# A change to a kernel

A Trainium2 kernel in raw Bass. Each change is traced through the code before it is run; then its result is given, and at the end why.

## The inputs

From the reference program:

~~~python
D_MODEL = 1024
BATCH = 1
SEQ = 1024
DEPTH = 2
DEC_BATCH = 8
DEC_SEQ = 8
PAST_LEN = 256
PAGE_SIZE = 128
N_A_LAYERS = DEPTH // 2
N_B_LAYERS = DEPTH - N_A_LAYERS
D_FF = 4 * D_MODEL
EPS = 1e-6
A_HEADS = 8
A_DK = D_MODEL // A_HEADS
A_DV = D_MODEL // A_HEADS
A_QK_W = A_HEADS * A_DK
A_V_W = A_HEADS * A_DV
A_CONV = 4
A_CHUNK = 64
A_CONV_W = 2 * A_QK_W + A_V_W
A_IN_W = A_CONV_W + A_V_W + 2 * A_HEADS
B_HEADS = 8
B_HD = D_MODEL // (2 * B_HEADS)
B_QK_W = B_HEADS * 2 * B_HD
B_V_W = B_HEADS * 2 * B_HD
ROPE_THETA = 500000.0
ROT_DIM = B_HD // 4
Q_BLOCK = 128
kernel_name = "yoco_gdn_diffattn_step"
~~~

The reference program's inputs, by name, type and shape:

~~~text
x_prompt: float32 [1, 1024, 1024]
x_sample: float32 [8, 8, 1024]
cache_k: float32 [20, 128, 8, 2, 64]
cache_v: float32 [20, 128, 8, 128]
page_table: int32 [8, 2]
state_delta: float32 [1, 8, 8, 128, 128]
state_conv: float32 [1, 8, 3, 3072]
ln_mix: float32 [2, 1024]
ln_mlp: float32 [2, 1024]
w_up: float32 [2, 1024, 4096]
w_down: float32 [2, 4096, 1024]
w_in_a: float32 [1, 1024, 4112]
conv_a: float32 [1, 4, 3072]
a_log: float32 [1, 8]
dt_bias: float32 [1, 8]
o_norm_a: float32 [1, 128]
w_out_a: float32 [1, 1024, 1024]
ln_kv: float32 [1024]
w_kv: float32 [1024, 2048]
k_norm: float32 [64]
w_q_b: float32 [1, 1024, 1024]
q_norm_b: float32 [1, 64]
lam_q1: float32 [1, 64]
lam_k1: float32 [1, 64]
lam_q2: float32 [1, 64]
lam_k2: float32 [1, 64]
subln_b: float32 [1, 128]
w_out_b: float32 [1, 1024, 1024]
~~~

## The kernel

This version passes the check below. Parts that the changes do not touch are left out, as marked.

~~~python
import math
import numpy as np
import concourse.bass as bass
from concourse import mybir
F32 = mybir.dt.float32
F32R = mybir.dt.float32r
BF16 = mybir.dt.bfloat16
I32 = mybir.dt.int32
ALU = mybir.AluOpType
ACT = mybir.ActivationFunctionType
AX = mybir.AxisListType
ds = bass.ds
P = 128
D = 1024
KC = D // P
SEQ = 1024
NB, NQ = 8, 8
NS = NB * NQ
# ... lines 19 to 24 stand in the diff
EPS = 1e-6
TAPS = 4
CONVW = 3 * D
U = SEQ // P + 1
UW = U * P
NG = 3
GW = 3 * P
LV = 7
HB = P // 2
B_HD = 64
ROT = B_HD // 4
THETA = 500000.0
PAST = 256
PAGE = 128
NPG = PAST // PAGE
LAM_INIT = 0.8 - 0.6 * math.exp(-0.3)
NEG = -1e30
def causal_mask():
    j, i = np.arange(P)[:, None], np.arange(P)[None, :]
    prompt = (i >= j).astype(np.float32)
    sample = ((i >= j) & (i // NQ == j // NQ)).astype(np.float32)
    return np.stack([prompt, prompt, prompt, sample], 1)
def level_masks():
    j, i = (np.arange(P) % HB)[:, None], np.arange(HB)[None, :]
    out = []
# ... lines 50 to 54 left out
def rope_tables():
    pos = np.concatenate([np.arange(SEQ), np.tile(PAST + np.arange(NQ), NB), np.zeros(TP - T)]).astype(np.float32)
# ... lines 57 to 59 left out
    for m in range(2):
        for half in range(2):
            r = slice(m * B_HD + half * ROT // 2, m * B_HD + (half + 1) * ROT // 2)
# ... lines 63 to 74 left out
        self.sem, self.per = nc.alloc_semaphore(name), per
# ... lines 76 to 87 left out
def program(nc, x_prompt, x_sample, cache_k, cache_v, page_table, state_delta, state_conv,
# ... lines 89 to 111 left out
    RSTD = mem.tensor("rstd", [P, TP])
    IDENT = mem.tensor("ident", [P, P])
    ONES = mem.tensor("ones", [P, P])
# ... lines 115 to 121 left out
    PS = nc.alloc_psum_tensor("ps", [P, 8, 512], F32)
# ... lines 123 to 127 left out
    def load_slab(sp, s, src, wide=False):
        dst = RAW[s.slot][:, :, :]
        if wide:
            dst = dst.rearrange("p (k a) c -> p k (a c)", a=2)
        sp.wait_ge(w_lo.sem, w_lo.at(s.n - 2))
        sp.dma_start(dst, src).then_inc(w_dma[s.slot], 16)
    def scale_slab(pool, s, g):
        pool.wait_ge(w_dma[s.slot], 16 * s.half + 16)
        if g is None:
            pool.sem_inc(w_scaled.sem, 1)
            return
        nc.gpsimd.tensor_tensor(RAW[s.slot][:, :, :], RAW[s.slot][:, :, :],
                                gain(g).unsqueeze(2).to_broadcast([P, KC, P]), ALU.mult).then_inc(w_scaled.sem, 1)
    def hi_slab(act, s):
        act.wait_ge(w_scaled.sem, w_scaled.at(s.n))
        act.wait_ge(w_used.sem, w_used.at(s.n - 2))
        nc.scalar.activation(WH[s.slot][:, :, :], RAW[s.slot][:, :, :], ACT.Copy).then_inc(w_hi.sem, 1)
    def lo_slab(dve, s):
        dve.wait_ge(w_hi.sem, w_hi.at(s.n))
        nc.vector.tensor_tensor(WL[s.slot][:, :, :], RAW[s.slot][:, :, :], WH[s.slot][:, :, :].bitcast(F32),
                                ALU.subtract).then_inc(w_lo.sem, 1)
    def slab_products(s, bank, xh, xl, ks, chunks, cols=None, first=True, last=True):
        for k in ks:
            for t, (w, x) in enumerate(((WH, xh), (WH, xl), (WL, xh))):
# ... lines 152 to 158 stand in the diff
        return PS[:, b:b + 3, 0:GRP]
    def grouped(ap):
        return ap.rearrange("p (g c) -> p g c", g=3)
    block_cm = nc.Block()
    block_stack = block_cm.__enter__()
    mem = Region(work_at)
    XIN = [mem.tensor(f"x_in{i}", [P, D]) for i in range(4)]
    PROWS = mem.tensor("param_rows", [44, P])
    CROWS = mem.tensor("conv_rows", [TAPS * 3 * H, P])
    SROWS = mem.tensor("state_conv_rows", [NB * (TAPS - 1), CONVW])
    LROW = mem.tensor("lam_row", [1, 2, 2, B_HD])
    LPROD = mem.tensor("lam_prod", [1, 2, B_HD])
    LSC = mem.tensor("lam_scalars", [1, 8])
    SSC = mem.tensor("sum_sq_token", [P, U])
    DIAG = [mem.tensor(f"diag{i}", [P, P]) for i in range(2)]
    SQ0 = mem.tensor("sq_token", [P, D])
    keep = Region(top - 12288)
    INC = keep.tensor("inc", [P, 4, P])
    LMASK = keep.tensor("level_masks", [P, LV, HB])
    BM = keep.tensor("batch_mask", [NS, NB])
    SCT = keep.tensor("state_conv_t", [P, 3, H, NB, TAPS - 1])
    HSA = keep.tensor("head_scalars_all", [P, H, 6, U])
    HS = keep.tensor("head_scalars", [P, 6, U])
    E8A = keep.tensor("sample_decay_all", [P, H, NB])
# ... lines 183 to 206 left out
    def start_sync(sp):
# ... lines 208 to 211 left out
        for t in range(U):
            if t == 4:
                const(ONES[:, :], np.ones((P, P), np.float32), "c_ones")
# ... lines 215 to 219 left out
                for m in range(2):
                    c = slice(m * B_HD, (m + 1) * B_HD)
# ... lines 222 to 236 left out
    def start_tensor(pe):
# ... lines 238 to 256 left out
        nc.tensor.matmul(PS[:, 3, 0:2], ONES[0:1, :], LSC[:, 4:6], start=True, stop=True).then_inc(l_pe.sem, 1)
# ... lines 258 to 262 left out
    def sum_bcast(pe, t):
        pe.wait_ge(t_dg.sem, t_dg.at(t))
        w = tile_width(t)
        nc.tensor.matmul(PS[:, t // 4, (t % 4) * P:(t % 4) * P + w], ONES[0:w, :], DIAG[t % 2][0:w, 0:w],
# ... lines 267 to 269 left out
    def start_scalar(act):
# ... lines 271 to 273 left out
            act.wait_ge(x_in[t % 4], 16 * (t // 4 + 1))
            if t == 0:
                act.wait_ge(pads.sem, pads.at(0))
            act.wait_ge(t_ss.sem, t_ss.at(t - 1))
            nc.scalar.activation(SQ0[0:w, :], XIN[t % 4][0:w, :], ACT.Square,
                                 accum_out=SSC[0:w, t:t + 1]).then_inc(t_ss.sem, 1)
            act.wait_ge(t_tr.sem, t_tr.at(t))
            b = 4 + 2 * (t % 2)
            for half in range(2):
                ins = nc.scalar.activation(XH[:, 4 * half:4 * half + 4, t * P:t * P + w],
                                           PS[:, b + half, :].rearrange("p (k c) -> p k c", k=4)[:, :, 0:w], ACT.Copy)
            ins.then_inc(t_hi.sem, 1)
        act.wait_ge(s_tr.sem, s_tr.at(0))
        nc.scalar.activation(PAR[:, :], PS[:, 3, 0:44], ACT.Copy).then_inc(s_cp.sem, 1)
        act.wait_ge(s_tr.sem, s_tr.at(1))
        nc.scalar.activation(CW[:, :, :, :].rearrange("p a b c -> p (a b c)"), PS[:, 3, 0:96], ACT.Copy).then_inc(s_cp.sem, 1)
        act.wait_ge(l_dv.sem, l_dv.at(1))
        nc.scalar.activation(LSC[:, 2:4], LSC[:, 0:2], ACT.Exp).then_inc(l_ac.sem, 1)
        act.wait_ge(l_pe.sem, l_pe.at(0))
        nc.scalar.activation(LAM[:, :], PS[:, 3, 0:2], ACT.Copy).then_inc(s_cp.sem, 1)
        act.wait_ge(s_tr.sem, s_tr.at(2))
        nc.scalar.activation(SCT[:, :, :, :, :].rearrange("p s h b w -> p (s h b w)").rearrange("p (k c) -> p k c", k=2),
                             PS[:, 4:6, 0:288], ACT.Copy).then_inc(s_cp.sem, 1)
    def start_vector(dve):
        nc.vector.memset(XH[:, :, T:TP].bitcast(F32), 0.0)
# ... lines 299 to 304 stand in the diff
            w = tile_width(t)
            dve.wait_ge(t_ss.sem, t_ss.at(t))
            dve.wait_ge(t_bc.sem, t_bc.at(t - 2))
            nc.vector.tensor_scalar(DIAG[t % 2][0:w, 0:w], IDENT[0:w, 0:w], SSC[0:w, t:t + 1], None,
                                    ALU.mult).then_inc(t_dg.sem, 1)
            dve.wait_ge(t_hi.sem, t_hi.at(t))
            b = 4 + 2 * (t % 2)
            for half in range(2):
                c = (slice(None), slice(4 * half, 4 * half + 4), slice(t * P, t * P + w))
                ins = nc.vector.tensor_tensor(XL[c], PS[:, b + half, :].rearrange("p (k c) -> p k c", k=4)[:, :, 0:w],
                                              XH[c].bitcast(F32), ALU.subtract)
            ins.then_inc(t_lo.sem, 1)
        dve.wait_ge(r_in, 16 * N_ROWS)
        nc.vector.tensor_tensor(LPROD[:, :, :], LROW[:, :, 0, :], LROW[:, :, 1, :], ALU.mult).then_inc(l_dv.sem, 1)
        dve.wait_ge(l_dv.sem, l_dv.at(0))
        nc.vector.tensor_reduce(LSC[:, 0:2], LPROD[:, :, :], AX.X, ALU.add).then_inc(l_dv.sem, 1)
        dve.wait_ge(l_ac.sem, l_ac.at(0))
        nc.vector.tensor_tensor(LSC[:, 6:7], LSC[:, 3:4], LSC[:, 2:3], ALU.subtract).then_inc(l_dv.sem, 1)
        dve.wait_ge(l_dv.sem, l_dv.at(2))
        for c, sign in ((4, 1.0), (5, -1.0)):
            nc.vector.tensor_scalar(LSC[:, c:c + 1], LSC[:, 6:7], -LAM_INIT, sign, ALU.add, ALU.mult).then_inc(l_dv.sem, 1)
    mem = Region(work_at)
    RP = [mem.tensor(f"conv_in_prompt{i}", [P, TAPS - 1 + SEQ]) for i in range(2)]
    RS = [mem.tensor(f"conv_in_sample{i}", [P, NB, TAPS - 1 + NQ]) for i in range(2)]
    QKV = [mem.tensor(f"{n}_t", [P, UW]) for n in "qkv"]
# ... lines 330 to 376 left out
    g_act = Steps(nc, "gate_scalar")
    g_dve = Steps(nc, "gate_vector")
    g_bf = Steps(nc, "gate_features")
    def gates_sync(sp):
        sp.wait_ge(t_dg.sem, t_dg.at(U - 1))
        sp.wait_ge(s_cp.sem, s_cp.at(3))
        end = 4 * D + 2 * H
        sp.dma_start(WBR[:, :, :], w_in_a[0, :, end - P:end].rearrange("(k p) c -> p k c", p=P)).then_inc(gp, 16)
        sp.dma_start(ADT[:, 0, :], a_log[0, :].partition_broadcast(P)).then_inc(gp, 16)
        sp.dma_start(ADT[:, 1, :], dt_bias[0, :].partition_broadcast(P)).then_inc(gp, 16)
        bo = np.kron(np.eye(P // NQ), np.ones((NQ, NQ))).astype(np.float32)
        sp.dma_start(BO8[:, :], nc.inline_tensor(bo, "c_batch_ones").ap()).then_inc(gp, 16)
        bm = np.zeros((P, NB), np.float32)
        bm[:NS] = np.repeat(np.eye(NB, dtype=np.float32), NQ, 0)
        sp.dma_start(BMF[:, :], nc.inline_tensor(bm, "c_batch_mask").ap()).then_inc(gp, 16)
    def gates_gpsimd(pool):
        pool.wait_ge(s_cp.sem, s_cp.at(0))
        pool.wait_ge(gp, 80)
        nc.gpsimd.tensor_tensor(WBR[:, :, :], WBR[:, :, :],
                                gain(G_MIX0).unsqueeze(2).to_broadcast([P, KC, P]), ALU.mult).then_inc(g_pool.sem, 1)
    def gates_tensor(pe):
        pe.wait_ge(g_dve.sem, g_dve.at(0))
        pe.wait_ge(t_lo.sem, t_lo.at(U - 1))
        pe.wait_ge(s_cp.sem, s_cp.at(3))
# ... lines 401 to 407 stand in the diff
        pe.wait_ge(n_ln.sem, n_ln.at(1))
        for u in range(U):
            w = tile_width(u)
            mm = nc.tensor.transpose(PS[0:w, u // 3, (u % 3) * P:(u % 3 + 1) * P], BAF[:, u * P:u * P + w],
                                     IDENT[:, :])
        mm.then_inc(g_pe.sem, 1)
        pe.wait_ge(g_dve.sem, g_dve.at(10))
        for u in range(U):
            nc.tensor.matmul(PS[:, 5, u * H:(u + 1) * H], INC[:, 0 if u < U - 1 else 3, :], HSA[:, :, 0, u],
                             start=True, stop=True)
        for u in range(U):
            nc.tensor.matmul(PS[:, 6, u * H:(u + 1) * H], ONES[:, :] if u < U - 1 else BO8[:, :], HSA[:, :, 0, u],
                             start=True, stop=True)
        pe.wait_ge(g_dve.sem, g_dve.at(11))
        nc.tensor.matmul(PS[:, 7, 0:H * NB], ONES[:, :], GZ[:, :, :].rearrange("p h b -> p (h b)"),
                         start=True, stop=True).then_inc(g_pe.sem, 1)
    def gates_scalar(act):
        act.wait_ge(g_pool.sem, g_pool.at(0))
        nc.scalar.activation(WBH[:, :, :], WBR[:, :, :], ACT.Copy).then_inc(g_act.sem, 1)
        act.wait_ge(t_bc.sem, t_bc.at(U - 1))
        nc.scalar.activation(RSTD[:, 0:SEQ].rearrange("p (a c) -> p a c", a=2), PS[:, 0:2, :], ACT.Ln,
                             scale=1.0 / D, bias=EPS).then_inc(n_ln.sem, 1)
        nc.scalar.activation(RSTD[:, SEQ:T], PS[:, 2, 0:NS], ACT.Ln, scale=1.0 / D, bias=EPS).then_inc(n_ln.sem, 1)
        act.wait_ge(n_ln.sem, n_ln.at(1))
        nc.scalar.activation(RSTD[:, 0:T], RSTD[:, 0:T], ACT.Exp, scale=-0.5).then_inc(n_rs.sem, 1)
        act.wait_ge(g_dve.sem, g_dve.at(4))
        nc.scalar.activation(GT[0][:, :, :], GT[0][:, :, :], ACT.Exp, scale=-1.0).then_inc(g_act.sem, 1)
        nc.scalar.activation(GT[2][:, :, :], GT[1][:, :, :], ACT.Abs).then_inc(g_act.sem, 1)
        act.wait_ge(g_act.sem, g_act.at(2))
        nc.scalar.activation(GT[2][:, :, :], GT[2][:, :, :], ACT.Exp, scale=-1.0).then_inc(g_act.sem, 1)
        act.wait_ge(g_act.sem, g_act.at(3))
        nc.scalar.activation(GT[2][:, :, :], GT[2][:, :, :], ACT.Ln, bias=1.0).then_inc(g_act.sem, 1)
        nc.scalar.activation(ADT[:, 0, :], ADT[:, 0, :], ACT.Exp).then_inc(g_act.sem, 1)
        act.wait_ge(g_dve.sem, g_dve.at(13))
        nc.scalar.activation(GT[0][:, :, :], HSA[:, :, 2, :], ACT.Exp).then_inc(g_act.sem, 1)
        nc.scalar.activation(HSA[:, :, 4, :], GT[3][:, :, :], ACT.Exp).then_inc(g_act.sem, 1)
        nc.scalar.activation(HSA[:, :, 5, :], PS[:, 6, 0:U * H].rearrange("p (u h) -> p h u", h=H),
                             ACT.Exp).then_inc(g_act.sem, 1)
        nc.scalar.activation(E8A[:, :, :], PS[:, 7, 0:H * NB].rearrange("p (h b) -> p h b", b=NB),
                             ACT.Exp).then_inc(g_act.sem, 1)
    def gates_vector(dve):
# ... lines 449 to 460 left out
        nc.vector.tensor_tensor(grouped(BAF[:, :]), banks(4), grouped(RSTD[:, :]), ALU.mult).then_inc(g_bf.sem, 1)
# ... lines 462 to 489 left out
        for i in range(3):
            nc.vector.memset(QKV[i][:, T:UW], 0.0)
        step(nc.vector.memset(QD[:, T:UW], 0.0))
# ... lines 493 to 540 left out
    def cols(u, n=1):
        return slice(u * P, (u + n) * P)
# ... lines 543 to 546 left out
    def b3(bank, n=3):
        return PS[:, bank, 0:n * P].rearrange("p (u c) -> p u c", u=n)
    def in_slab(g, s):
        return Slab(4 * g + s) if isinstance(g, int) else Slab(4 + s, 4, g - 1)
    def half_rows(v):
        return slice(v * HB, (v + 1) * HB)
    def hcols(x, n=1):
        return slice(x * HB, (x + n) * HB)
# ... lines 555 to 582 left out
    def pe_norm(pe, steps, sq, ln, i, c):
# ... lines 584 to 589 left out
        nc.tensor.matmul(PS[:, b, 0:GRP], ONES[:, :], SQ[:, c * GRP:(c + 1) * GRP],
# ... lines 591 to 715 left out
        mm = nc.tensor.matmul(PS[:, 3, 0:NS], VB[:, last, :], UI[:, last, 0:NS], start=False, stop=True,
                              skip_group_check=True)
# ... lines 718 to 728 left out
        mm = nc.tensor.matmul(PS[:, 3, 0:NS], U8[:, :], ATT[0:NS, last, 0:NS], start=False, stop=True,
                              skip_group_check=True)
# ... lines 731 to 787 left out
    def act_norm(act, sq, pe_s, ln, i, src, scale):
        nc.scalar.activation(SQ[:, :], src, ACT.Square).then_inc(sq.sem, 1)
        for c in range(3):
            act.wait_ge(pe_s.sem, pe_s.at(i, c + 1))
            nc.scalar.activation(RN[:, c * GRP:(c + 1) * GRP], PS[:, 6 + c % 2, 0:GRP], ACT.Ln,
                                 scale=scale, bias=EPS).then_inc(ln.sem, 1)
        act.wait_ge(ln.sem, ln.at(i, 3))
        nc.scalar.activation(RN[:, :], RN[:, :], ACT.Exp, scale=-0.5).then_inc(ln.sem, 1)
    def silu(act, g, s):
        if s < 3:
            act.wait_ge(a_cv.sem, a_cv.at(3 * g + s))
            nc.scalar.activation(QKV[s][:, 0:T], QKV[s][:, 0:T], ACT.Silu).then_inc(a_si.sem, 1)
# ... lines 800 to 803 left out
    def delta_main_scalar(act, h):
        act.wait_ge(d_pu.sem, d_pu.at(h, 0))
        for G in range(NG):
            act.wait_ge(d_pg.sem, d_pg.at(h, G + 1))
            act.wait_ge(d_df.sem, d_df.at(h, G + 1))
            nc.scalar.activation(DT[:, G * GW:(G + 1) * GW], DT[:, G * GW:(G + 1) * GW], ACT.Exp).then_inc(d_ex.sem, 1)
            nc.scalar.activation(EC[:, G * GW:(G + 1) * GW], PS[:, G, 0:GW], ACT.Exp).then_inc(d_ex.sem, 1)
        for r in range(NR):
# ... lines 812 to 818 left out
            rows = slice(0, P) if L < LV - 1 else half_rows(1)
# ... lines 820 to 825 left out
        for G in range(NG):
            act.wait_ge(d_pw.sem, d_pw.at(h, G + 1))
            act.wait_ge(d_py.sem, d_py.at(h))
            nc.scalar.activation(g3(WT, G), b3(G), ACT.Copy, scale=-1.0).then_inc(d_wc.sem, 1)
# ... lines 830 to 891 left out
    def delta_main_vector(dve, h):
# ... lines 893 to 902 left out
        for G in range(NG):
            c = slice(G * GW, (G + 1) * GW)
# ... lines 905 to 951 left out
    def state_vector(dve, h, t):
# ... lines 953 to 963 left out
        for half in range(2):
            b = slice(4 * half, 4 * half + 4)
            nc.vector.tensor_tensor(SB8[:, b, :], SB8[:, b, :], PS[:, 5 - half, :].rearrange("p (b c) -> p b c", b=4),
                                    ALU.add).then_inc(d_st.sem, 1)
    def conv_tap(dve, h, g, s, w):
# ... lines 969 to 976 left out
        for out, src in ((QKV[s][:, 0:SEQ], RP[s % 2][:, w:w + SEQ]),
                         (QKV[s][:, SEQ:T].rearrange("p (b q) -> p b q", b=NB), RS[s % 2][:, :, w:w + NQ])):
# ... lines 979 to 983 left out
    def evacuate(dve, g, s):
        n = in_slab(g, s).n
        dve.wait_ge(w_used.sem, w_used.at(n))
        if s == 3:
            dve.wait_ge(o_mu.sem, o_mu.at(g - 1))
            nc.vector.tensor_tensor(grouped(ZS[:, :]), banks(0), grouped(RSTD[:, :]), ALU.mult).then_inc(a_ev.sem, 2)
# ... lines 990 to 997 left out
        nc.vector.tensor_tensor(p[:, o:o + 2 * GRP].rearrange("p (g c) -> p g c", g=2), PS[:, 0:2, 0:GRP],
                                RSTD[:, 0:2 * GRP].rearrange("p (g c) -> p g c", g=2), ALU.mult)
        r = SEQ - 2 * GRP
        nc.vector.tensor_tensor(p[:, o + 2 * GRP:o + SEQ], PS[:, 2, 0:r], RSTD[:, 2 * GRP:SEQ], ALU.mult)
        nc.vector.tensor_tensor(q[:, :, o:o + NQ], PS[:, 2, r:r + NS].rearrange("p (b q) -> p b q", b=NB),
                                RSTD[:, SEQ:T].rearrange("p (b q) -> p b q", b=NB), ALU.mult).then_inc(a_ev.sem, 1)
# ... lines 1004 to 1157 left out
    SQA = mem.tensor("sq_sum", [P, TP])
# ... lines 1159 to 1166 left out
    class Proj:
# ... lines 1168 to 1217 left out
        def vector(self, dve):
# ... lines 1219 to 1222 left out
            nc.vector.memset(SQA[:, :], 0.0).then_inc(self.zero.sem, 1)
# ... lines 1224 to 1244 left out
        def gpsimd(self, pool):
            pool.wait_ge(self.zero.sem, self.zero.at(0))
            def body(j, gain_next):
                for s in range(2):
# ... lines 1249 to 1251 left out
                    nc.gpsimd.tensor_tensor(SQA[:, :], SQA[:, :], SQT[:, :], ALU.add).then_inc(self.sums.sem, 1)
# ... lines 1253 to 1256 left out
    class Mlp:
        def __init__(self, name, nb, layer, gain_col, before, next_gain, last):
# ... lines 1259 to 1265 left out
            self.rs = Steps(nc, name + "_rstd", 4)
# ... lines 1267 to 1302 left out
                load_slab(sp, n, w_up[self.layer][:, ds(g * 4 * P + s * P, P)].rearrange("(k p) c -> p k c", p=P))
            else:
                load_slab(sp, n, w_down[self.layer][ds(g * 4 * P, 4 * P), s * 2 * P:(s + 1) * 2 * P].rearrange(
                    "(k p) c -> p k c", p=P), wide=True)
        def first_loads(self, sp):
            for s in range(2):
                self.load(sp, "up", 0, s, Slab(self.nb + s))
        def sync(self, sp):
            def body(part, kind, g, par, s, n, o, op, u, up, d, after):
                if part != "head" or s >= 2:
                    self.load(sp, kind, g, s, n)
            self.run(sp, body)
        def tensor(self, pe):
            def body(part, kind, g, par, s, n, o, op, u, up, d, after):
                first = part == "head" and s == 0
                pe.wait_ge(w_lo.sem, w_lo.at(n.n))
                if kind == "up":
                    pe.wait_ge(self.free.sem, self.free.at(o - 2))
                    for k in range(KC):
                        if first:
                            self.before.x_ready(pe, k)
                        mm = slab_products(n, 3 * op, XH, XL, [k], KC)
                    mm.then_inc(w_used.sem, 1)
                    if first:
                        pe.wait_ge(self.before.sums.sem, self.before.sums.at(KC - 1))
# ... lines 1328 to 1334 stand in the diff
                    pe.wait_ge(self.lo.sem, self.lo.at(4 * g + 3))
                for a in range(2):
                    pe.wait_ge(self.free.sem, self.free.at(o + a - 2))
                    mm = slab_products(n, 3 * ((op + a) % 2), HID[par][0], HID[par][1], range(4), 4,
                                       cols=slice(a * P, (a + 1) * P))
                    mm.then_inc(self.half.sem if a == 0 else w_used.sem, 1)
            self.run(pe, body)
        def scalar(self, act):
            def body(part, kind, g, par, s, n, o, op, u, up, d, after):
                if after != "next" or not self.last:
                    hi_slab(act, Next(n))
                if part == "head" and s == 0:
# ... lines 1347 to 1353 stand in the diff
                if kind == "up":
                    t = TMP[up][:, :]
                    act.wait_ge(self.free.sem, self.free.at(o))
                    nc.scalar.activation(t, t, ACT.Square).then_inc(self.hid.sem, 1)
                    act.wait_ge(self.hid.sem, self.hid.at(u, 1))
                    nc.scalar.activation(HID[par][0][:, s, :], t, ACT.Copy).then_inc(self.hid.sem, 1)
                elif part == "tail" and g == 7 and not self.last:
                    for a in range(2):
                        m = 2 * s + a
                        act.wait_ge(self.free.sem, self.free.at(o + a))
                        nc.scalar.activation(XH[:, m, :], ACC[:, m, :], ACT.Copy).then_inc(self.xh.sem, 1)
                        act.wait_ge(self.sums.sem, self.sums.at(m, 0))
                        nc.scalar.activation(SQT[:, :], ACC[:, m, :], ACT.Square).then_inc(self.sq.sem, 1)
            self.run(act, body)
        def vector(self, dve):
            def body(part, kind, g, par, s, n, o, op, u, up, d, after):
                if after != "next" or not self.last:
                    lo_slab(dve, Next(n))
                if kind == "up":
                    dve.wait_ge(w_used.sem, w_used.at(n.n))
                    if part == "head" and s == 0:
                        dve.wait_ge(self.rs.sem, self.rs.at(0))
                    dve.wait_ge(self.lo.sem, self.lo.at(u - 2))
                    nc.vector.scalar_tensor_tensor(grouped(TMP[up][:, :]), banks(3 * op), 0.0, grouped(RSTD[:, :]),
                                                   ALU.max, ALU.mult).then_inc(self.free.sem, 1)
                    return
                for a in range(2):
                    m = 2 * s + a
# ... lines 1382 to 1389 left out
                    if part == "tail" and g == 7 and not self.last:
                        if m == 0:
                            dve.wait_ge(self.rs.sem, self.rs.at(0))
                            nc.vector.memset(SQA[:, :], 0.0).then_inc(self.zero.sem, 1)
# ... lines 1394 to 1397 left out
        def gpsimd(self, pool):
            def body(part, kind, g, par, s, n, o, op, u, up, d, after):
# ... lines 1400 to 1407 left out
                elif part == "tail" and g == 7 and not self.last:
                    for a in range(2):
# ... lines 1410 to 1413 left out
                        nc.gpsimd.tensor_tensor(SQA[:, :], SQA[:, :], SQT[:, :], ALU.add).then_inc(self.sums.sem, 1)
# ... lines 1415 to 1430 left out
    SIN = mem.tensor("rope_sin", [P, TP])
    kq_at = mem.at
    KQ = [mem.tensor(f"{n}_roped", [P, TP]) for n in "kq"]
    RB = [mem.tensor(f"kqv_raw{i}", [P, TP]) for i in range(2)]
    sq_at = mem.at
    SQB = mem.tensor("kq_squared", [P, TP])
    RNB = mem.tensor("kq_rstd", [P, TP])
    SWS = Region(sq_at).tensor("swapped_sin", [P, TP])
# ... lines 1439 to 1454 left out
    BO64 = mem.tensor("map_ones", [P, P])
    SWAP = mem.tensor("rope_swap", [P, P])
# ... lines 1457 to 1468 left out
    b_rs = Steps(nc, "att_rstd", 4)
# ... lines 1470 to 1476 left out
    b_t1 = Steps(nc, "kq_swapped_sin", 3)
# ... lines 1478 to 1530 left out
    def att_sync(sp):
# ... lines 1532 to 1542 left out
        for dst, a, name in ((COS[:, :], tables[:, 0], "c_cos"), (SIN[:, :], tables[:, 1], "c_sin"),
                             (BO64[:, :], np.kron(np.eye(2), np.ones((B_HD, B_HD))), "c_map_ones"),
                             (SWAP[:, :], rope_swap(), "c_swap"),
# ... lines 1546 to 1563 left out
            else:
                for s in range(2):
                    att_load(sp, j + a, 1 - a, s)
            for n in range(NB * NPG):
                number = page(n)
                if n == 0:
                    sp.wait_ge(b_pt.sem, b_pt.at(h))
                elif n == NB * NPG - 1:
                    sp.wait_ge(b_kc.sem, b_kc.at(h))
                sp.dma_start(CP[:, n, :], cache_v[number, :, ds(h, 1), :].rearrange(
                    "a t b d -> (a t b) d")).then_inc(b_vin, 16)
            cols_h = ds(h * P, P)
            sp.dma_start(k_prompt[0].rearrange("t h m d -> t (h m d)")[:, cols_h].rearrange("(u p) c -> p u c", p=P),
                         KTM[:, 0:NT, :]).then_inc(b_ko, 16)
            sp.dma_start(k_sample.rearrange("b q h m d -> (b q) (h m d)")[:, cols_h], KTM[0:NS, NT, :]).then_inc(b_ko, 16)
            sp.wait_ge(b_vc.sem, b_vc.at(h))
            sp.dma_start(v_prompt[0].rearrange("t h d -> t (h d)")[:, cols_h].rearrange("(u p) c -> p u c", p=P),
                         VT[:, 0:NT, :]).then_inc(b_vo, 16)
            sp.dma_start(v_sample.rearrange("b q h d -> (b q) (h d)")[:, cols_h], VT[0:NS, NT, :]).then_inc(b_vo, 16)
        over_heads(sp, body)
    def map_rows(m):
        return slice(m * B_HD, (m + 1) * B_HD)
    def kq_sums(pe, i):
        for c in range(3):
            if c == 0:
# ... lines 1589 to 1595 stand in the diff
            if c == 0:
# ... lines 1597 to 1603 stand in the diff
    def score_row(i, m):
        b = score_bank(i, m)
        return PS[:, b, 0:(i + 1) * P] if i < 4 else \
            PS[:, b:b + 2, :].rearrange("p b c -> p (b c)")[:, 0:(i + 1) * P]
    def scores(pe, h, i):
        d = slice((i % 4) * P, (i % 4 + 1) * P)
        queries = [KQ[1][map_rows(m), i * P:(i + 1) * P] for m in range(2)]
        for m in range(2):
            if 2 <= i < 4:
                pe.wait_ge(b_ex.sem, b_ex.at(h, 2 * (i - 2) + m + 1))
            elif i >= 4:
                pe.wait_ge(b_ex.sem, b_ex.at(h, 2 * (i - 1) + m + 1))
        for c in range(i // 4 + 1):
            n = min(i * P - 512 * c, 512)
            if n > 0:
                for m in range(2):
                    nc.tensor.matmul(PS[:, score_bank(i, m) + c, 0:n], queries[m],
                                     KQ[0][map_rows(m), 512 * c:512 * c + n], start=True, stop=True)
        for m in range(2):
            nc.tensor.matmul(PS[:, score_bank(i, m) + i // 4, d], queries[m], KQ[0][map_rows(m), i * P:(i + 1) * P],
                             start=True, stop=False)
        for part in range(2):
            for m in range(2):
                mm = nc.tensor.matmul(PS[:, score_bank(i, m) + i // 4, d], IDH[map_rows(m), part, :],
                                      MDH[map_rows(m), part, :], start=False, stop=part == 1)
# ... lines 1629 to 1657 left out
    def out_sum(pe, h, p):
# ... lines 1659 to 1662 left out
        nc.tensor.matmul(PS[:, 7, 0:w], ONES[:, :], SQO[p % 2][:, 0:w], start=True, stop=True).then_inc(b_os.sem, 1)
    def att_tensor(pe):
        pe.wait_ge(mlp0.free.sem, mlp0.free.at(95))
        def body(j, a, last):
            h = 2 * j + a
            for s in range(3):
# ... lines 1669 to 1671 left out
                    pe.wait_ge(b_ex.sem, b_ex.at(h, 0))
                elif s == 1:
                    pe.wait_ge(b_tc.sem, b_tc.at(h, 0))
                    pe.wait_ge(b_on.sem, b_on.at(h, 0))
                else:
                    pe.wait_ge(b_ev.sem, b_ev.at(h, 1))
                for k in range(KC):
                    if isinstance(h, int) and h == 0 and s == 0:
                        mlp0.x_ready(pe, k)
                    mm = slab_products(n, 3 * (s % 2), XH, XL, [k], KC)
                    if s == 0 and not (isinstance(h, int) and h == 0):
                        if k == 1:
                            values(pe, h - 1, NT)
                            out_sum(pe, h - 1, NT - 1)
                        elif k == 3:
                            out_sum(pe, h - 1, NT)
                    if s > 0 and k == 2:
                        pe.wait_ge(b_ct.sem, b_ct.at(NBC - 1))
                        kq_sums(pe, 2 * h + s - 1)
                    if s > 0 and k == 5:
                        kq_swaps(pe, s - 1, 2 * h + s - 1)
                mm.then_inc(w_used.sem, 1)
                if isinstance(h, int) and h == 0 and s == 0:
                    pe.wait_ge(mlp0.sums.sem, mlp0.sums.at(KC - 1))
# ... lines 1696 to 1702 stand in the diff
            for r in range(4):
                if r >= 2:
                    pe.wait_ge(b_pc.sem, b_pc.at(h, r - 1))
                for x in range(4):
                    mm = nc.tensor.transpose(PS[:, 6 + r % 2, x * P:(x + 1) * P], CP[:, 4 * r + x, :], IDENT[:, :])
                mm.then_inc(b_pt.sem, 1)
            for src, done, bank in ((KQ[0], b_kt, 3), (RB[0], b_vt, 0)):
                if bank == 3:
                    pe.wait_ge(b_rp.sem, b_rp.at(2 * h))
                    pe.wait_ge(b_ev.sem, b_ev.at(h, 2))
                else:
                    pe.wait_ge(b_ev.sem, b_ev.at(h, 3))
                for g in range(3):
                    for x in range(3):
                        u = 3 * g + x
                        w = tile_width(u)
                        mm = nc.tensor.transpose(PS[0:w, bank + g, x * P:(x + 1) * P],
                                                 src[:, u * P:u * P + w], IDENT[:, :])
                    mm.then_inc(done.sem, 1)
            pe.wait_ge(b_qz.sem, b_qz.at(h))
            pe.wait_ge(b_kc.sem, b_kc.at(h))
            pe.wait_ge(b_pc.sem, b_pc.at(h))
            for b in range(NB):
                nc.tensor.matmul(PS[:, 4, 0:PAST], QZ[:, b * P:(b + 1) * P],
                                 KCT[:, NPG * b:NPG * (b + 1), :].rearrange("p n c -> p (n c)"),
                                 start=(b == 0), stop=(b == NB - 1))
            nc.tensor.matmul(PS[:, 4, PAST:PAST + NS], QF[:, :], KQ[0][:, SEQ:T], start=True, stop=False)
            nc.tensor.matmul(PS[:, 4, PAST:PAST + NS], IDB[:, :], MSB[:, :], start=False, stop=True).then_inc(b_ss.sem, 1)
            pe.wait_ge(b_vc.sem, b_vc.at(h))
            scores(pe, h, 0)
            pe.wait_ge(b_sv.sem, b_sv.at(h))
            for c in range(3):
                w = P if c < 2 else NS
                mm = nc.tensor.matmul(PS[0:w, 5, c * NS:(c + 1) * NS], SPB[:, c * P:c * P + w], CM[:, :],
                                      start=True, stop=True)
            mm.then_inc(b_sa.sem, 1)
            for i in range(NT):
                if i + 1 < NT:
                    scores(pe, h, i + 1)
                probs_transpose(pe, h, i)
                for p in outputs_of_step(i):
                    values(pe, h, p)
                    if p > 0:
                        out_sum(pe, h, p - 1)
        over_heads(pe, body)
        values(pe, H - 1, NT)
        out_sum(pe, H - 1, NT - 1)
        out_sum(pe, H - 1, NT)
    def att_scalar(act):
# ... lines 1752 to 1758 stand in the diff
        act.wait_ge(b_rs.sem, b_rs.at(0))
        mlp0.x_ready(act, KC - 1)
        def body(j, a, last):
            h = 2 * j + a
            for s in range(2):
                i = 2 * h + s
                hi_slab(act, Next(att_slab(j, a, s)))
                act.wait_ge(b_ev.sem, b_ev.at(h, s + 1))
                act.wait_ge(b_rp.sem, b_rp.at(i - 1))
                nc.scalar.activation(SQB[:, :], RB[s][:, :], ACT.Square).then_inc(b_sq.sem, 1)
# ... lines 1769 to 1775 stand in the diff
                                     bias=0.0 if s == 0 else -0.5 * math.log(B_HD)).then_inc(b_ln.sem, 1)
            hi_slab(act, Next(att_slab(j, a, 2)))
            act.wait_ge(b_tt.sem, b_tt.at(h, 0))
            for r in range(4):
                act.wait_ge(b_pt.sem, b_pt.at(h, r + 1))
                nc.scalar.activation(KCT[:, 4 * r:4 * r + 4, :].rearrange("p n c -> p (n c)"), PS[:, 6 + r % 2, :],
                                     ACT.Copy).then_inc(b_pc.sem, 1)
            for dst, src0, ready, done, out in ((KTM, 3, b_kt, b_kc, b_ko), (VT, 0, b_vt, b_vc, b_vo)):
                act.wait_ge(out, 32 * h)
                if dst is VT:
                    act.wait_ge(b_pv.sem, b_pv.at(h, 0))
                for g in range(3):
                    act.wait_ge(ready.sem, ready.at(h, g + 1))
                    if g < 2:
                        nc.scalar.activation(dst[:, 3 * g:3 * g + 3, :], b3(src0 + g), ACT.Copy).then_inc(done.sem, 1)
                    else:
                        nc.scalar.activation(dst[:, 6:8, :], b3(src0 + g, 2), ACT.Copy)
                        nc.scalar.activation(dst[0:NS, 8, :], PS[0:NS, src0 + g, 2 * P:3 * P], ACT.Copy).then_inc(done.sem, 1)
            act.wait_ge(b_sv.sem, b_sv.at(h, 2))
            act.wait_ge(b_sa.sem, b_sa.at(h, 0))
            nc.scalar.activation(SPB[:, :], PS[:, 4, 0:PAST + NS], ACT.Exp, bias=SC[:, NT, 1, 0:1],
                                 accum_out=SC[:, NT, 2, 0:1]).then_inc(b_se.sem, 1)
            def exps(i):
                if i < 2:
# ... lines 1800 to 1804 left out
                for m in range(2):
                    act.wait_ge(b_mx.sem, b_mx.at(h, 4 * i + 2 * m + 2))
                    nc.scalar.activation(PB[i % 2][:, m, 0:(i + 1) * P], score_row(i, m),
                                         ACT.Exp, bias=SC[:, i, 1, m:m + 1], accum_out=SC[:, i, 2, m:m + 1]
# ... lines 1809 to 1825 left out
            def out_rstd(p):
                w = tile_width(out_tile(p))
                act.wait_ge(b_os.sem, b_os.at(h, p + 1))
                nc.scalar.activation(RNO[p % 2][:, 0:w], PS[:, 7, 0:w], ACT.Ln, scale=2.0 ** -64 / P,
                                     bias=EPS * 2.0 ** -64).then_inc(b_on.sem, 1)
                act.wait_ge(b_on.sem, b_on.at(h, 2 * p + 1))
                nc.scalar.activation(RNO[p % 2][:, 0:w], RNO[p % 2][:, 0:w], ACT.Exp, scale=-0.5,
# ... lines 1833 to 1850 left out
    def att_vector(dve):
        def constants():
            dve.wait_ge(b_in, 16 * 7)
            nc.vector.memset(MIX[:, :, T:TP], 0.0).then_inc(b_ct.sem, 1)
# ... lines 1855 to 1860 left out
            nc.vector.tensor_copy(LC[0:NS, :], ONES[0:NS, 0:1]).then_inc(b_ct.sem, 1)
            nc.vector.tensor_copy(LC[NS:P, :], LAM[NS:P, 0:1]).then_inc(b_ct.sem, 1)
            dve.wait_ge(b_ct.sem, b_ct.at(NBC - 1))
        def body(j, a, last):
            h = 2 * j + a
            lo_slab(dve, Next(att_slab(j, a, 0)))
            for s in range(2):
                i = 2 * h + s
                dve.wait_ge(w_used.sem, w_used.at(att_slab(j, a, s).n))
                if s == 0:
                    dve.wait_ge(b_vt.sem, b_vt.at(h, 0))
                else:
                    dve.wait_ge(b_rp.sem, b_rp.at(i - 2))
                if isinstance(h, int) and h == 0 and s == 0:
                    dve.wait_ge(b_rs.sem, b_rs.at(0))
                nc.vector.tensor_tensor(grouped(RB[s][:, :]), banks(3 * s), grouped(RSTD[:, :]), ALU.mult
                                        ).then_inc(b_ev.sem, 1)
                if isinstance(h, int) and h == 0 and s == 0:
                    constants()
                dve.wait_ge(b_ln.sem, b_ln.at(i))
                dve.wait_ge(b_ev.sem, b_ev.at(h, s + 1))
                col = C_KNORM if s == 0 else C_QNORM
                nc.vector.scalar_tensor_tensor(RB[s][:, :], RB[s][:, :], PAR[:, col:col + 1], RNB[:, :], ALU.mult,
                                               ALU.mult).then_inc(b_nm.sem, 1)
                lo_slab(dve, Next(att_slab(j, a, s + 1)))
# ... lines 1886 to 1893 stand in the diff
            dve.wait_ge(b_rp.sem, b_rp.at(2 * h + 1))
            dve.wait_ge(b_ss.sem, b_ss.at(h, 0))
            for m in range(2):
                r = map_rows(m)
                q = KQ[1][r, SEQ:T]
                nc.vector.tensor_copy(QF[r, m * NS:(m + 1) * NS], q)
                ins = nc.vector.tensor_copy(
                    QZ[r, 0:NB * (P + NQ)].rearrange("p (b c) -> p b c", b=NB)[:, :, m * NS:m * NS + NQ],
                    q.rearrange("p (b q) -> p b q", b=NB))
            ins.then_inc(b_qz.sem, 1)
            def maxima(i):
                for m in range(2):
                    dve.wait_ge(b_s.sem, b_s.at(h, 2 * i + m + 1))
                    nc.vector.tensor_reduce(SC[:, i, 0, m:m + 1], score_row(i, m), AX.X, ALU.max).then_inc(b_mx.sem, 1)
                    dve.wait_ge(b_mx.sem, b_mx.at(h, 4 * i + 2 * m + 1))
                    nc.vector.tensor_scalar(SC[:, i, 1, m:m + 1], SC[:, i, 0, m:m + 1], -1.0, None, ALU.mult
                                            ).then_inc(b_mx.sem, 1)
            def combine(i):
                dve.wait_ge(b_ex.sem, b_ex.at(h, 2 * i + 2))
                p = PB[i % 2]
                n = (i + 1) * P
                nc.vector.reciprocal(SC[:, i, 3, :], SC[:, i, 2, :]).then_inc(b_av.sem, 1)
                dve.wait_ge(b_av.sem, b_av.at(h, 4 * i + 1))
                nc.vector.tensor_scalar(SC[:, i, 4, 0:1], SC[:, i, 3, 1:2], LAM[:, 0:1], None, ALU.mult).then_inc(b_av.sem, 1)
                nc.vector.tensor_scalar(p[:, 0, 0:n], p[:, 0, 0:n], SC[:, i, 3, 0:1], None, ALU.mult).then_inc(b_av.sem, 1)
# ... lines 1919 to 1951 left out
    def att_gpsimd(pool):
        def body(j, a, last):
# ... lines 1954 to 1956 left out
            for s in range(2):
# ... lines 1958 to 1961 left out
                nc.gpsimd.tensor_tensor(KQ[s][:, :], RB[s][:, :], COS[:, :], ALU.mult).then_inc(b_rp.sem, 1)
                pool.wait_ge(b_t1.sem, b_t1.at(i))
                pool.wait_ge(b_rp.sem, b_rp.at(i, 1))
                nc.gpsimd.tensor_tensor(KQ[s][:, :], KQ[s][:, :], SWS[:, :], ALU.add).then_inc(b_rp.sem, 1)
# ... lines 1966 to 2073 left out
~~~

## The check

Each version is built for the chip and then run in the instruction-level simulator with its race detector on. The run must end, and the outputs must be finite and agree with the reference within bounds. A version can fail by a data race, a semaphore race, a deadlock, NaN or inf, wrong values, a read of memory that it has not written, or a refusal by the build. The simulator fills memory that was never written with NaN and refuses most reads of bytes that still belong to an earlier tile.

## Change 1, to the kernel above

~~~diff
--- before.py
+++ after.py
@@ -19,6 +19,7 @@
 T = SEQ + NS
 GRP = 364
 TP = 3 * GRP
+WIDTH = [GRP, GRP, T - 2 * GRP]
 H = 8
 DH = D // H
 FF = 4 * D
@@ -152,7 +153,7 @@
                 wt = w[s.slot][:, k, :] if cols is None else \
                     w[s.slot][:, :, :].rearrange("p (k a) c -> p k (a c)", a=2)[:, k, cols]
                 for g in range(3):
-                    mm = nc.tensor.matmul(PS[:, bank + g, 0:GRP], wt, x[:, k, g * GRP:(g + 1) * GRP],
+                    mm = nc.tensor.matmul(PS[:, bank + g, 0:WIDTH[g]], wt, x[:, k, g * GRP:g * GRP + WIDTH[g]],
                                           start=(k == 0 and t == 0), stop=(k == chunks - 1 and t == 2))
         return mm
     def banks(b):
@@ -299,6 +300,7 @@
         nc.vector.memset(XL[:, :, T:TP].bitcast(F32), 0.0)
         nc.vector.memset(MIX[:, :, T:TP], 0.0)
         nc.vector.memset(RSTD[:, T:TP], 0.0)
+        nc.vector.memset(PS[:, 2:4, WIDTH[2]:GRP], 0.0)
         nc.vector.memset(SSC[:, :], 0.0).then_inc(pads.sem, 1)
         dve.wait_ge(c_in, 16 * N_CONST)
         for t in range(U):
@@ -401,7 +403,7 @@
         for k in range(KC):
             for t, (w, x) in enumerate(((WBH, XH), (WBH, XL), (WBL, XH))):
                 for g in range(3):
-                    mm = nc.tensor.matmul(PS[:, 4 + g, 0:GRP], w[:, k, :], x[:, k, g * GRP:(g + 1) * GRP],
+                    mm = nc.tensor.matmul(PS[:, 4 + g, 0:WIDTH[g]], w[:, k, :], x[:, k, g * GRP:g * GRP + WIDTH[g]],
                                           start=(k == 0 and t == 0), stop=(k == KC - 1 and t == 2))
         mm.then_inc(g_pe.sem, 1)
         pe.wait_ge(g_bf.sem, g_bf.at(0))
@@ -1328,7 +1330,7 @@
                         for c in range(3):
                             if c == 2:
                                 pe.wait_ge(self.rs.sem, self.rs.at(0, 1))
-                            nc.tensor.matmul(PS[:, 6 + c % 2, 0:GRP], ONES[:, :], SQA[:, c * GRP:(c + 1) * GRP],
+                            nc.tensor.matmul(PS[:, 6 + c % 2, 0:WIDTH[c]], ONES[:, :], SQA[:, c * GRP:c * GRP + WIDTH[c]],
                                              start=True, stop=True).then_inc(self.ss.sem, 1)
                     return
                 if s == 0:
@@ -1347,7 +1349,7 @@
                     exp_ln_set()
                     for c in range(3):
                         act.wait_ge(self.ss.sem, self.ss.at(0, c + 1))
-                        nc.scalar.activation(RSTD[:, c * GRP:(c + 1) * GRP], PS[:, 6 + c % 2, 0:GRP], ACT.Ln,
+                        nc.scalar.activation(RSTD[:, c * GRP:c * GRP + WIDTH[c]], PS[:, 6 + c % 2, 0:WIDTH[c]], ACT.Ln,
                                              scale=1.0 / D, bias=EPS).then_inc(self.rs.sem, 1)
                     act.wait_ge(self.rs.sem, self.rs.at(0, 3))
                     nc.scalar.activation(RSTD[:, :], RSTD[:, :], ACT.Exp, scale=-0.5).then_inc(self.rs.sem, 1)
@@ -1589,7 +1591,7 @@
                 pe.wait_ge(b_sq.sem, b_sq.at(i))
             if c == 2:
                 pe.wait_ge(b_ln.sem, b_ln.at(i, 1))
-            nc.tensor.matmul(PS[:, 6 + c % 2, 0:GRP], BO64[:, :], SQB[:, c * GRP:(c + 1) * GRP],
+            nc.tensor.matmul(PS[:, 6 + c % 2, 0:WIDTH[c]], BO64[:, :], SQB[:, c * GRP:c * GRP + WIDTH[c]],
                              start=True, stop=True).then_inc(b_pe.sem, 1)
     def kq_swaps(pe, s, i):
         for c in range(3):
@@ -1597,7 +1599,7 @@
                 pe.wait_ge(b_nm.sem, b_nm.at(i))
             if c == 2:
                 pe.wait_ge(b_t1.sem, b_t1.at(i, 1))
-            nc.tensor.matmul(PS[:, 6 + c % 2, 0:GRP], SWAP[:, :], RB[s][:, c * GRP:(c + 1) * GRP],
+            nc.tensor.matmul(PS[:, 6 + c % 2, 0:WIDTH[c]], SWAP[:, :], RB[s][:, c * GRP:c * GRP + WIDTH[c]],
                              start=True, stop=True).then_inc(b_sw.sem, 1)
     def score_bank(i, m):
         return 2 * m + (i % 2 if i < 4 else 0)
@@ -1696,7 +1698,7 @@
                     for c in range(3):
                         if c == 2:
                             pe.wait_ge(b_rs.sem, b_rs.at(0, 1))
-                        nc.tensor.matmul(PS[:, 6 + c % 2, 0:GRP], ONES[:, :], SQA[:, c * GRP:(c + 1) * GRP],
+                        nc.tensor.matmul(PS[:, 6 + c % 2, 0:WIDTH[c]], ONES[:, :], SQA[:, c * GRP:c * GRP + WIDTH[c]],
                                          start=True, stop=True).then_inc(b_sum.sem, 1)
             pe.wait_ge(b_t1.sem, b_t1.at(2 * h + 1))
             pe.wait_ge(b_kin, 16 * NB * NPG * (h + 1))
@@ -1752,7 +1754,7 @@
         exp_ln_set()
         for c in range(3):
             act.wait_ge(b_sum.sem, b_sum.at(0, c + 1))
-            nc.scalar.activation(RSTD[:, c * GRP:(c + 1) * GRP], PS[:, 6 + c % 2, 0:GRP], ACT.Ln,
+            nc.scalar.activation(RSTD[:, c * GRP:c * GRP + WIDTH[c]], PS[:, 6 + c % 2, 0:WIDTH[c]], ACT.Ln,
                                  scale=1.0 / D, bias=EPS).then_inc(b_rs.sem, 1)
         act.wait_ge(b_rs.sem, b_rs.at(0, 3))
         nc.scalar.activation(RSTD[:, :], RSTD[:, :], ACT.Exp, scale=-0.5).then_inc(b_rs.sem, 1)
@@ -1769,7 +1771,7 @@
                 act.wait_ge(b_nm.sem, b_nm.at(i, 0))
                 for c in range(3):
                     act.wait_ge(b_pe.sem, b_pe.at(i, c + 1))
-                    nc.scalar.activation(RNB[:, c * GRP:(c + 1) * GRP], PS[:, 6 + c % 2, 0:GRP], ACT.Ln,
+                    nc.scalar.activation(RNB[:, c * GRP:c * GRP + WIDTH[c]], PS[:, 6 + c % 2, 0:WIDTH[c]], ACT.Ln,
                                          scale=1.0 / B_HD, bias=EPS).then_inc(b_ln.sem, 1)
                 act.wait_ge(b_ln.sem, b_ln.at(i, 3))
                 nc.scalar.activation(RNB[:, :], RNB[:, :], ACT.Exp, scale=-0.5,
@@ -1886,8 +1888,9 @@
                 dve.wait_ge(b_rp.sem, b_rp.at(i, 0))
                 for c in range(3):
                     dve.wait_ge(b_sw.sem, b_sw.at(i, c + 1))
-                    nc.vector.tensor_tensor(SWS[:, c * GRP:(c + 1) * GRP], PS[:, 6 + c % 2, 0:GRP],
-                                            SIN[:, c * GRP:(c + 1) * GRP], ALU.mult).then_inc(b_t1.sem, 1)
+                    g = slice(c * GRP, c * GRP + WIDTH[c])
+                    nc.vector.tensor_tensor(SWS[:, g], PS[:, 6 + c % 2, 0:WIDTH[c]], SIN[:, g], ALU.mult
+                                            ).then_inc(b_t1.sem, 1)
             dve.wait_ge(w_used.sem, w_used.at(att_slab(j, a, 2).n))
             dve.wait_ge(b_rp.sem, b_rp.at(2 * h, 1))
             nc.vector.tensor_tensor(grouped(RB[0][:, :]), banks(0), grouped(RSTD[:, :]), ALU.mult).then_inc(b_ev.sem, 1)
~~~

### Trace

1. Hunks in order.
 - `WIDTH = [GRP, GRP, T - 2 * GRP]`: T = 1088, GRP = 364, TP = 1092, so WIDTH = [364, 364, 360].
 - `slab_products`: the third group writes columns 0:360 of bank+2.
 - `start_vector`: new memset of `PS[:, 2:4, 360:364]`, before the `pads` increment.
 - `gates_tensor`: bank 6 is written 0:360.
 - `Mlp.tensor` and `Mlp.scalar`: sums into bank 6, then Ln into RSTD 728:1088.
 - `kq_sums`, `kq_swaps`: bank 6 for c = 2, 360 columns.
 - `att_tensor`, `att_scalar`: the same for RSTD, and for RNB.
 - `att_vector`: SWS written 728:1088.
 No semaphore count changes.

2. Shapes. Matmul operands must agree: output 0:360 and moving `x[:, k, 728:1088]` both have 360 columns. 360 fp32 fit one 2 KiB bank. With g = 0, 1, 2 the index into WIDTH is valid, and c runs over 0..2 likewise. The vector memset writes 4-byte elements in PSUM, which VectorE may do according to the Trainium skill's page "PSUM — Partial Sum Buffer". The builder has nothing new to refuse here.

3. Who still reads 360:364? `banks(b)` returns `PS[:, b:b + 3, 0:GRP]`, so bank b+2 is read at all 364 columns. Its printed uses are banks(4) (bank 6), banks(0) (bank 2) and banks(3) (bank 5). Each needs an earlier writer of those four columns.
 Bank 2: `sum_bcast` at t = 8 writes only 0:64 of bank 2, so nothing in the start phase would cover 360:364. The new memset does.
 Bank 6: the start transposes feed `b = 4 + 2 * (t % 2)`. At t = 7, b = 6 and half 0 is bank 6, with four blocks of 128 columns, read by ScalarE as `PS[:, b + half, :]`. Columns 360:364 lie in block 2 at offset 104:108, written for w = 128. At t = 8 banks 4 and 5 are used.
 Bank 5: t = 6, half 1, w = 128 covers the block; t = 8 rewrites only the first 64 of each block. So after the start phase the bytes are finite x values.
 All three banks are initialised.

4. Does clearing of written bits hurt those columns? By the same page, `first_mm` clears bits and not data, and an engine read returns the data. A narrower first matmul leaves 360:364 with the old value. No later accumulation touches these columns in `slab_products`.

5. Is the memset ordered against TensorE on banks 2 and 3? Bank 2's first writer is `sum_bcast(8)`, which waits `t_dg.at(8)`, incremented by VectorE long after the memset. Bank 3 takes parameter transposes, whose placement is in left-out lines. ScalarE drains them (`s_tr.at(0)`) after its tile loop. If they come after the transpose loop, they follow `t_hi`, whose first increment follows ScalarE's wait on `pads.at(0)`; that would order them. The last bank 3 matmul follows l_dv work on VectorE. Columns 360:364 are also disjoint from 0:44 and 0:96 in bytes, but a bank conflict does not go by bytes, so a small doubt stays on the unseen placement.

6. Gates and layer A. BAF pads = bank 6 stale x times RSTD[T:TP]. RSTD pads were memset to 0, and the gates Exp covers only `RSTD[:, 0:T]`, so BAF pads are 0. `evacuate` reads `PS[:, 2, r:r + NS]` with r = 1024 - 728 = 296, ending at 360: exactly the written width. ZS uses banks(0) with zero pads in RSTD. Closed.

7. RSTD pads in the MLP. Ln now writes 0:1088, then `activation(RSTD[:, :], RSTD[:, :], Exp, scale=-0.5)` covers 1092. On the first such pass, with pads still 0, they become 1. A further pass gives exp(-0.5) = 0.607. If an unseen part of Proj had set them otherwise, the old value would be 1000 and the new one still finite. Formerly the pads held exp(-0.5 ln EPS) = 1000. Finite in every case.

8. Stale PSUM now enters TMP, HID and ACC pads. Could something huge arrive, such as the -1e30 mask? Score rows: i = 2, m = 1 uses bank 2 with the diagonal at 256:384, which includes 360:364 and holds -1e30. But i = 4..7, m = 1 puts chunk c = 0 in bank 2 with n = 512, unmasked, so 360:364 is overwritten by ordinary scores before the head ends. i = 6 masks bank 3 at 256:384, and i = 7 overwrites 0:384 there; bank 3 is not a third bank of any printed use. Bank 4's mask sits at 256:320. Bank 5 gets transposes and sample columns up to 192. So what the pads pick up is ordinary in size, and a square stays finite.
 Do pads leak into real columns? The matmul moving operands that the change narrows now stop at 1088; `KQ[0][:, SEQ:T]` stops at T; the attention transposes use w = 64 for u = 8; elementwise work is column by column. They do not leak.

9. SWS pads. SWS is at `sq_at`, the same bytes as SQB. `SQB[:, :]` is written in full by Square for every i before the three SWS products, so `SWS[:, :]` read by GpSimd has finite squares in 1088:1092. The producer is ordered: b_sq, then b_pe, b_ln, b_nm, b_sw, b_t1. No race.

10. RNB pads. Three Ln writes now cover 0:1088, then `activation(RNB[:, :], RNB[:, :], Exp, ...)` reads 1092 columns. Who wrote RNB[:, 1088:1092]? No printed line does before i = 0. RNB sits in the attention part of the manual work region, whose base and neighbours are left out; the delta phase with QKV at 1152 columns each, RP and others used a region from `work_at`, so these bytes probably hold finite data from it. Were they untouched, Exp would read NaN; were they below about -177, Exp would overflow. The result goes to RB pads and KQ pads, neither read by a later matmul. So outputs are safe, but the read itself could be refused. After i = 0 the pad iterates through exp(-x/2) and stays bounded. This remains open on left-out addresses.

11. PSUM norm banks. Readers of banks 6 and 7 in `Mlp.scalar`, `att_scalar` for RSTD and RNB, and the SWS product all take 0:WIDTH[c], matching the writers. `act_norm` and `pe_norm` stay at GRP on both sides. Waits such as `b_ln.at(i, 1)` and `b_t1.at(i, 1)` count the same increments as before, so no deadlock or semaphore race appears.

12. Weighing. Real columns receive the same arithmetic, and stale pads never reach an output. The riskiest new access is the RNB pad read at the first head, not closed by a printed line but likely to fall on bytes the larger earlier phases wrote; next is the bank 3 part of the memset. The riskiest PSUM read, bank 2, is closed by the new memset. The forecast is a pass, with an uninitialised read as the main alternative.

Verdict before the run: it passes the check (chance of passing: 69 in 100).

### Result

The version read memory that it had not written, or went out of bounds.

~~~text
RuntimeError: Attempt to read data for sbuf tensor kq_rstd_155 (id: 111) accessed memory that's potentially conflicting with
  - acc_140 (line 101, 
~~~

## Trying a fix

Step 10 left this open: `kq_rstd_155` (id 111) is RNB, whose pads 1088:1092 belong to `acc_140` (its line 101; message cut there). This repair stops both RNB reads at T. Step 9's SWS read meets pads owned by SQB, so it is narrowed too; memsets would trust unseen aliases.

~~~diff
--- before.py
+++ after.py
@@ -1775,5 +1775,5 @@
                                          scale=1.0 / B_HD, bias=EPS).then_inc(b_ln.sem, 1)
                 act.wait_ge(b_ln.sem, b_ln.at(i, 3))
-                nc.scalar.activation(RNB[:, :], RNB[:, :], ACT.Exp, scale=-0.5,
+                nc.scalar.activation(RNB[:, 0:T], RNB[:, 0:T], ACT.Exp, scale=-0.5,
                                      bias=0.0 if s == 0 else -0.5 * math.log(B_HD)).then_inc(b_ln.sem, 1)
             hi_slab(act, Next(att_slab(j, a, 2)))
@@ -1883,5 +1883,5 @@
                 dve.wait_ge(b_ev.sem, b_ev.at(h, s + 1))
                 col = C_KNORM if s == 0 else C_QNORM
-                nc.vector.scalar_tensor_tensor(RB[s][:, :], RB[s][:, :], PAR[:, col:col + 1], RNB[:, :], ALU.mult,
+                nc.vector.scalar_tensor_tensor(RB[s][:, 0:T], RB[s][:, 0:T], PAR[:, col:col + 1], RNB[:, 0:T], ALU.mult,
                                                ALU.mult).then_inc(b_nm.sem, 1)
                 lo_slab(dve, Next(att_slab(j, a, s + 1)))
@@ -1966,5 +1966,5 @@
                 pool.wait_ge(b_t1.sem, b_t1.at(i))
                 pool.wait_ge(b_rp.sem, b_rp.at(i, 1))
-                nc.gpsimd.tensor_tensor(KQ[s][:, :], KQ[s][:, :], SWS[:, :], ALU.add).then_inc(b_rp.sem, 1)
+                nc.gpsimd.tensor_tensor(KQ[s][:, 0:T], KQ[s][:, 0:T], SWS[:, 0:T], ALU.add).then_inc(b_rp.sem, 1)
                 if s == 0:
                     scale_slab(pool, Next(att_slab(j, a, 2)), None if last else G_KV)
~~~

The three Ln pieces write exactly RNB 0:1088, and the three products write exactly SWS 0:1088, so the narrowed reads meet only bytes written under their own names. RB pads still come from `banks` and KQ pads from the COS product; no printed matmul reads either. No instruction, increment or byte of space is added. The remaining risk is another pad read in left-out lines, or a later fault that this one hid. A pass is likely. Chance of passing: 85 in 100.

The patched version passed the check.

The run confirms that the version with all three narrowed instructions passes; the patched version was not run on a chip. The patch cures the fault: neither pad is read any more, and every width that the change narrowed stays. It gives up only the pad results. "SWS read meets pads owned by SQB" rests on the code, since no run tested that hunk alone. A memset of `RNB[:, T:TP]`, ordered after the last use of the earlier tensor's bytes and before the first `Exp`, is another possible repair for RNB, if no left-out tensor reuses those bytes (not run).

## Why change 1 failed

The deciding rule is the check's: most reads of bytes that still belong to an earlier tile are refused, and this `Exp` makes such a read. Before the change, the third `Ln` ran over all of GRP and wrote the pads of `RNB` under that name. The third `SWS` product did the same for the pads that GpSimd read.

On a chip, the printed code sends the four stale columns elementwise into the pads of `RB` and `KQ`. The printed products and transposes stop at T, so real columns are not harmed. Only the checker objects (not run).

The trace in hindsight. Step 10 reached the exact place, asked "Who wrote RNB[:, 1088:1092]?" and answered that no printed line does before the first head. It then weighed whether the bytes "probably hold finite data" from an earlier phase and called the matter open on addresses. Addresses could not save it: for this `Exp`, a read of bytes never written fails the check, and bytes of an earlier tensor are refused. Both branches fail, so the printed `Ln` and `Exp` widths settled the forecast. Step 12 repeats the error when it counts "bytes the larger earlier phases wrote" in favour of a pass.

Step 9 is also wrong by the same rule. It lets `SQB[:, :]` stand as writer of the `SWS` pads because `SWS` lies at `sq_at`. Its ordering chain shows only that there is no race. The patched version no longer makes that read, but no run shows its refusal.

The doubt in step 5 about the memset of `PS[:, 2:4, WIDTH[2]:GRP]` is not what the message reports. The patched version keeps that line and passes.

To carry over. When a change narrows the writes of a padded buffer in reused SBUF, check each remaining full-width read for a writer of the pad under that same tensor name. Finite bytes left by an earlier or aliased tensor do not satisfy this check.
